# A change to a kernel

A Trainium2 kernel in Tile. Each change is traced through the code before it is run; then its result is given, and at the end why.

## The inputs

From the reference program:

~~~python
D_MODEL = 1024
BATCH = 1
SEQ = 512
DEPTH = 2
N_MIXERS = 2
EPS = 1e-6
NEG_INF = -1e30
HG_HEADS = 8
HG_DK = 128
HG_DV = D_MODEL // HG_HEADS
HG_CHUNK = 64
NSA_HEADS = 16
NSA_KV = 4
NSA_GROUP = NSA_HEADS // NSA_KV
NSA_HD = D_MODEL // NSA_HEADS
CMP_LEN = 32
CMP_STRIDE = 16
SEL_LEN = 64
SEL_TOPK = 16
WINDOW = 512
Q_BLOCK = 32
FORCED_SCORE = 1e4
D_FF = 2816
CONV_W = 3
DEPTH_2 = 1
FFN_RES_WEIGHT = 0.5
CONV_DIM = D_MODEL
CONV_K = 3
GLA_HEADS = 4
GLA_DK = D_MODEL // 2 // GLA_HEADS
GLA_DV = D_MODEL // GLA_HEADS
GLA_QK = GLA_HEADS * GLA_DK
GLA_V = GLA_HEADS * GLA_DV
GATE_RANK = 16
GATE_TAU = 16.0
CHUNK = 64
IN_SIZES = (CONV_DIM, CONV_DIM, CONV_DIM, GLA_QK, GLA_QK, GLA_V, GATE_RANK, GLA_V, D_MODEL, D_MODEL)
IN_COLS = sum(IN_SIZES)
SPLIT_POINTS = tuple(int(s) for s in np.cumsum(IN_SIZES)[:-1])
_drawn_inputs = setup_inputs
def setup_inputs(seed=0):
    out = dict(first_inputs(seed))
    for name, value in second_inputs(seed + 1).items():
        if name != "x":
            out[name + "_2"] = value
    return out
def setup_inputs(seed=0):
    import zlib
    import numpy as np
    out = dict(_drawn_inputs(seed))
    spreads = {}
    factors = {'norm_mix': 4.277,
     'norm_ffn': 4.864,
     'hg_gnorm': 8.0,
     'nsa_cmp_pe': 4.323,
     'ffn_conv_b': 7.454,
     'norm_ffn1_g_2': 5.104,
     'norm_mix_g_2': 2.9,
     'gate_b_2': 4.664,
     'gla_norm_g_2': 96.659,
     'norm_ffn2_g_2': 36.008,
     'final_norm_g_2': 20.286}
    for name, (base, spread) in spreads.items():
        noise = np.random.default_rng([zlib.crc32(name.encode()), seed]).standard_normal(out[name].shape)
        drawn = base * np.exp(spread * noise) if base else spread * noise
        out[name] = __import__('jax').numpy.asarray(drawn.astype(out[name].dtype))
    for name, factor in factors.items():
        out[name] = (out[name] * factor).astype(out[name].dtype)
    return out
~~~

## The kernel

This version passes the check below. Parts that the changes do not touch are left out, as marked.

~~~python
import heapq
from contextlib import ExitStack
import numpy as np
import concourse.bacc as bacc
import concourse.bass as bass
import concourse.tile as tile
from concourse import mybir
from concourse.bass_utils import run_bass_kernel_spmd
from concourse.masks import make_identity
F32 = mybir.dt.float32
F32R = mybir.dt.float32r
I32 = mybir.dt.int32
AF = mybir.ActivationFunctionType
OP = mybir.AluOpType
AX = mybir.AxisListType
# ... lines 16 to 23 left out
RAW_BUFS, HL_BUFS, W2_BUFS = 2, 3, 10
# ... lines 25 to 31 left out
class Weave:
# ... lines 33 to 37 left out
    def spawn(self, gen, delay=0.0):
        task = Task(gen)
        self.n += 1
        heapq.heappush(self.q, (self.t + delay, self.n, task))
        return task
# ... lines 43 to 54 left out
    def pe(self, c):
        self.t += c
        if not self.busy:
            while self.q and self.q[0][0] <= self.t:
                self._run(heapq.heappop(self.q)[2])
    def wait(self, task):
        assert not self.busy
        while not task.done:
            i = next(i for i, e in enumerate(self.q) if e[2] is task)
            self.q[i] = self.q[-1]
            self.q.pop()
            heapq.heapify(self.q)
            if self._run(task):
                i = min((e for e in self.q if e[2] is not task), key=lambda e: (e[0], e[1]))
                self.q.remove(i)
                heapq.heapify(self.q)
                self._run(i[2])
    def wait_in(self, task):
        while not task.done:
            yield None
class Builder:
# ... lines 76 to 78 left out
        self.I = I
        self.out = out
        self.wv = Weave()
# ... lines 82 to 85 left out
    def mark(self, name):
        if MARKS is not None:
            n = self.nc.get_next_instruction_name()
            MARKS.append((int("".join(c for c in str(n) if c.isdigit())), name))
    def t(self, shape, tag, bufs=1, dt=F32):
        self.nm += 1
        return self.sb.tile(shape, dt, name=f"{tag}_{self.nm}", tag=tag, bufs=bufs)
    def big(self, tag, dt=F32):
        return self.t([128, 8, 512], tag, 1, dt)
    def w2(self, dt=F32):
        return self.t([128, 512], "w2", W2_BUFS, dt)
    def pg(self, shape=None):
        self.nm += 1
        return self.ps.tile(shape or [128, 512], F32, name=f"pg_{self.nm}", tag="g", bufs=4)
    def pa(self, i, shape=None):
        self.nm += 1
        return self.ps.tile(shape or [128, 512], F32, name=f"pa{i}_{self.nm}", tag=f"a{i}", bufs=1)
    def w_init(self, blocks):
# ... lines 104 to 108 left out
        self.w_hold = False
        self.w_held = []
# ... lines 111 to 120 left out
    def w_split(self, i, slow=True):
# ... lines 122 to 124 left out
        while i != self.w_split_i:
            yield None
        _, _, nk, _, ncol = self.wb[i]
        raw = self.w_raw.pop(i)
        h = self.t([128, nk, ncol], "wh", HL_BUFS, F32R)
        l = self.t([128, nk, ncol], "wl", HL_BUFS, F32R)
        self.w_hl[i] = (h, l)
        step = max(1, 512 // ncol)
        for k in range(0, nk, step):
            e = min(nk, k + step)
            nc.scalar.activation(h[:, k:e], raw[:, k:e], AF.Copy)
            nc.vector.tensor_tensor(l[:, k:e], raw[:, k:e], h[:, k:e].bitcast(F32), op=OP.subtract)
            if slow:
                yield 1.4
        self.w_split_i += 1
        self.w_dma()
    def w_start(self):
        self.w_dma()
        self.w_dma()
        for i in range(HL_BUFS):
            self.w_task[i] = self.wv.spawn(self.w_split(i))
    def w_get(self, want):
        i = self.w_use_i
        assert self.wb[i][1:] == want[1:] and str(self.wb[i][0]) == str(want[0]), (self.wb[i], want)
        self.w_use_i += 1
        self.wv.wait(self.w_task.pop(i))
        return self.w_hl.pop(i)
    def w_done(self, delay=0.7):
        i = self.w_done_i + HL_BUFS
        self.w_done_i += 1
        if i < len(self.wb):
            if self.w_hold:
# ... lines 157 to 167 stand in the diff
        mm(o, wh, xl, start=False, stop=False)
        mm(o, wl, xh, start=False, stop=last)
    def fm(self, X, jobs, halves=False, kint=False, waits=(), last_delay=0.7):
        xh, xl = X
        got = {}
        parts = HALVES if halves else FULL
        for i, (lo, hi) in enumerate(parts):
            n = hi - lo
            if halves and i < len(waits):
                self.wv.wait(waits[i])
            for jb, (b, ev) in enumerate(jobs):
                if jb not in got:
                    got[jb] = self.w_get(b)
                h, l = got[jb]
                nk, ncol = b[2], b[4]
                mts = [(m, min(128, ncol - m * 128)) for m in range((ncol + 127) // 128)]
                groups = [mts] if kint else [[m] for m in mts]
                for grp in groups:
                    pss = [self.pg() for _ in grp]
                    for k in range(nk):
                        for (m, mw), p in zip(grp, pss):
                            c = slice(m * 128, m * 128 + mw)
                            self.mm3(p[:mw, :n], h[:, k, c], l[:, k, c], xh[:, k, lo:hi], xl[:, k, lo:hi],
                                     k == 0, k == nk - 1)
                            self.wv.pe(3 * n * 0.000424)
                    for (m, mw), p in zip(grp, pss):
                        ev(m, p, lo, hi)
                if i == len(parts) - 1:
                    self.w_done(last_delay if jb == len(jobs) - 1 else 0.7)
    def tm(self, X, jobs, halves=False, waits=()):
# ... lines 198 to 203 left out
        for i, (j, t) in enumerate(order):
            if halves and i % (2 * nj) == 0 and i // (2 * nj) < len(waits):
                self.wv.wait(waits[i // (2 * nj)])
            b, ev = jobs[j]
# ... lines 208 to 211 left out
            p = self.pg()
            for k in range(nk):
                tk = slice(t * 128, t * 128 + 128)
                mm = self.nc.tensor.matmul
                mm(p[:, :n], xh[:, k, tk], h[:, k, :], start=k == 0, stop=False)
                mm(p[:, :n], xh[:, k, tk], l[:, k, :], start=False, stop=False)
                mm(p[:, :n], xl[:, k, tk], h[:, k, :], start=False, stop=k == nk - 1)
                self.wv.pe(3 * n * 0.000424)
            ev(t, p)
            if t == 3:
                self.w_done()
    def split(self, h, l, src, engine="act"):
        if engine == "act":
            self.nc.scalar.activation(h, src, AF.Copy)
        else:
            self.nc.vector.tensor_copy(h, src)
        self.nc.vector.tensor_tensor(l, src, h.bitcast(F32), op=OP.subtract)
    def norm_new(self, double=None):
        self.n_double = double
        self.n_acc = [[self.w2() for _ in range(KT - NPE + 1)] for _ in range(1 if double is None else 2)]
    def norm_add(self, k, lo, hi):
        nc = self.nc
        for i, acc in enumerate(self.n_acc):
            sc = 1.0 if i == 0 else self.n_double[:, k:k + 1]
            x = self.x[:, k, lo:hi]
            if k == 0 or k >= NPE:
                sq = acc[0 if k == 0 else k - NPE + 1]
                nc.scalar.activation(sq[:, lo:hi], x, AF.Square, scale=sc)
            else:
                sq = self.w2()
                nc.scalar.activation(sq[:, lo:hi], x, AF.Square, scale=sc)
                nc.gpsimd.tensor_tensor(acc[0][:, lo:hi], acc[0][:, lo:hi], sq[:, lo:hi], op=OP.add)
    def norm_sum(self, lo, hi, ps, accs):
        mm = self.nc.tensor.matmul
        for j in range(lo // 128, hi // 128):
            c = slice(j * 128, j * 128 + 128)
            for i, acc in enumerate(accs):
                mm(ps[:, c], acc[:, c], self.ones, start=i == 0, stop=i == len(accs) - 1)
                self.wv.pe(0.22)
    def rstd(self, ps, lo, hi):
# ... lines 252 to 254 left out
        sums = ps.rearrange("p (j m) -> p j m", m=128)[:, a:b, 0]
        nc.scalar.activation(r[:, a:b], sums, AF.Sqrt, bias=self.eps, scale=1.0 / D)
        nc.vector.reciprocal(r[:, a:b], r[:, a:b])
        return r
    def bcast(self, ps, r, lo, hi):
        for j in range(lo // 128, hi // 128):
            self.nc.tensor.matmul(ps[:, j * 128:j * 128 + 128], r[:, j:j + 1].to_broadcast([128, 128]),
                                  self.ident, start=True, stop=True)
            self.wv.pe(0.22)
    def norm_outs(self, X, lo, hi, steps):
        nc = self.nc
        pend = None
        for k in range(KT + 1):
# ... lines 268 to 277 left out
            if pend is not None:
                pk, pt, psh = pend
                xl, ph = X[1][:, pk, lo:hi], X[0][:, pk, lo:hi].bitcast(F32)
# ... lines 281 to 286 left out
            if k < KT:
                pend = (k, t1, sh)
    def norm_half(self, X, lo, hi, gs, sh=None, prev=None):
# ... lines 290 to 307 left out
        if prev is not None:
            yield from self.wv.wait_in(prev)
# ... lines 310 to 327 left out
        self.ident = self.t([128, 128], "ident")
# ... lines 329 to 333 left out
    def params(self):
        I, nc = self.I, self.nc
# ... lines 336 to 348 left out
        for gi, g in enumerate(groups):
            n = sum(m for _, m in g)
            st = self.t([128, 128], "pst", 1)
# ... lines 352 to 417 left out
        tiles = []
# ... lines 419 to 444 left out
    def resid(self, first_mt, scale, norm):
        nc = self.nc
        def ev(m, p, lo, hi):
            mt = first_mt + m
            x = self.x[:, mt, lo:hi]
            sc = scale if isinstance(scale, float) else scale[:, mt:mt + 1]
            if scale == 1.0 and isinstance(scale, float):
                nc.vector.tensor_tensor(x, p[:, :hi - lo], x, op=OP.add)
            else:
                nc.vector.scalar_tensor_tensor(x, p[:, :hi - lo], sc, x, op0=OP.mult, op1=OP.add)
            if norm:
                self.norm_add(mt, lo, hi)
        return ev
    def out_proj(self, X, blocks, scale, norm=True, after_half=None, kint_first=True, nhalf=None):
# ... lines 459 to 467 left out
        def ev(m, p, lo, hi):
            base(m, p, lo, hi)
            if m == 1:
                after_half(lo, hi)
        jobs[-1] = (b, ev)
        self.fm(X, jobs, halves=True, last_delay=W_DELAY)
    def norm_to(self, gs, sh=None, double=None, tags=("hTh", "hTl")):
        st = {}
# ... lines 476 to 480 left out
    def next_norm(self, gs, sh=None, tags=("hTh", "hTl")):
        X = self.norm_tiles(tags)
# ... lines 483 to 508 left out
    def hg_core(self, pair, v, o, B, done, gated, gain):
        nc, mm = self.nc, self.nc.tensor.matmul
        par = pair % 2
        st = []
# ... lines 513 to 556 left out
        for a, s in enumerate(st):
# ... lines 558 to 576 left out
            po = self.pa(3)
# ... lines 578 to 610 left out
    def hgrn(self, X, waits):
        nc = self.nc
        w = self.I["hg_w_in"][0]
        blk = lambda c: (w, 0, 8, c, 256)
# ... lines 615 to 617 left out
        def ev_v(i):
            def ev(t, p):
                nc.scalar.activation(v[:, t, i * 256:i * 256 + 256], p[:, :256], AF.Copy)
# ... lines 621 to 625 left out
        def pair_qf(pair, first=False):
            if pair >= 2:
                self.wv.wait(tasks[pair - 2])
            base = (pair % 2) * 6
            def ev_q(m, p, lo, hi):
                nc.scalar.activation(sl(base + m * 3)[:, lo:hi], p[:, :hi - lo], AF.Copy)
# ... lines 632 to 641 left out
            def core():
                if prev is not None:
                    yield from self.wv.wait_in(prev)
# ... lines 645 to 657 left out
        def ev_g(i):
            def ev(m, p, lo, hi):
                h = i * 2 + m
                if h in done:
                    s_ = self.w2()
                    nc.scalar.activation(s_, p, AF.Silu)
                    nc.vector.scalar_tensor_tensor(o[:, h, :], o[:, h, :], gain, s_, op0=OP.mult, op1=OP.mult)
                else:
                    gated.add(h)
                    nc.scalar.activation(o[:, h, :], p, AF.Silu)
# ... lines 668 to 671 left out
        for t in tasks:
            self.wv.wait(t)
# ... lines 674 to 685 left out
    def ffn(self, X, waits, up, down, scale, after, conv=None):
# ... lines 687 to 689 left out
        for r, (a, b) in enumerate(self.ROUNDS):
            self.mark('  up%d' % r)
            mh, ml = self.big("b0", F32R), self.big("b1", F32R)
            for t in range(a, b, 2):
                act = {}
                edge = {}
                def ev_a(m, p, lo, hi):
# ... lines 697 to 703 left out
                    if conv is None:
# ... lines 705 to 708 left out
                    nc.scalar.activation(c[:, lo:hi], p[:, :n], AF.Identity, scale=w(2), bias=cb[:, f:f + 1])
                    for j, d in ((1, 1), (0, 2)):
                        nc.vector.scalar_tensor_tensor(c[:, lo + d:hi], p[:, :n - d], w(j), c[:, lo + d:hi],
                                                       op0=OP.mult, op1=OP.add)
                    if lo:
                        e = edge[m]
                        nc.vector.scalar_tensor_tensor(c[:, lo:lo + 2], e, w(0), c[:, lo:lo + 2],
                                                       op0=OP.mult, op1=OP.add)
                        nc.vector.scalar_tensor_tensor(c[:, lo:lo + 1], e[:, 1:2], w(1), c[:, lo:lo + 1],
                                                       op0=OP.mult, op1=OP.add)
                    elif hi < S:
# ... lines 720 to 722 left out
                def ev_v(m, p, lo, hi):
# ... lines 724 to 726 left out
                    self.split(mh[:, f, lo:hi], ml[:, f, lo:hi], s_[:, lo:hi])
                first = r == 0 and t == a
                self.fm(X, [((up, 0, 8, t * 128, 256), ev_a), ((up, 0, 8, DFF + t * 128, 256), ev_v)],
# ... lines 730 to 732 left out
            self.mark('  dn%d' % r)
            self.out_proj((mh, ml), [(down, a, b - a, i * 256, 256) for i in range(4)], scale,
                          norm=r == len(self.ROUNDS) - 1, after_half=after)
    NSA_COLS = (1792, 2304, 2560, 1024, 1280, 1536, 2048, 0, 256, 512, 768)
    def nsa_tables(self):
        nc = self.nc
        self.E = self.w2()
        nc.gpsimd.iota(self.E, pattern=[[-1, 512]], base=384, channel_multiplier=1,
                       allow_small_or_imprecise_dtypes=True)
        nc.gpsimd.affine_select(self.E, self.E, pattern=[[-1, 512]], compare_op=OP.is_ge, fill=1e33,
                                base=384, channel_multiplier=1)
        self.Ec = self.t([128, 4, 32], "Ec")
        nc.gpsimd.iota(self.Ec, pattern=[[128, 4], [-16, 32]], base=0, channel_multiplier=1,
                       allow_small_or_imprecise_dtypes=True)
        nc.vector.tensor_scalar(self.Ec, self.Ec, -15.5, None, op0=OP.add)
        nc.gpsimd.affine_select(self.Ec, self.Ec, pattern=[[128, 4], [-16, 32]], compare_op=OP.is_ge,
                                fill=1e33, base=-31, channel_multiplier=1)
        self.hm = self.t([128, 4], "hm")
        nc.vector.memset(self.hm, 0.0)
        for i in range(4):
            nc.vector.memset(self.hm[i * 32:i * 32 + 32, i:i + 1], 1.0)
# ... lines 754 to 757 left out
        self.zero = self.t([128, 1], "zero")
        nc.vector.memset(self.zero, 0.0)
        I = self.I
        self.cw1, self.cw2, self.cpe = [], [], []
        small = self.w2()
        for c in range(2):
            w1 = [self.w2().rearrange("p (l o) -> p l o", o=64) for _ in range(2)]
# ... lines 765 to 769 left out
            w2 = small[:64, c * 128:c * 128 + 64]
            nc.scalar.dma_start(w2, I["nsa_cmp_w2"][0, c])
            pe = small[:32, c * 128 + 64:c * 128 + 128]
            nc.scalar.dma_start(pe, I["nsa_cmp_pe"][0, c])
            pp = self.pa(c)
            nc.tensor.transpose(pp[:64, :32], pe, self.ident[:32, :32])
            pt = self.t([128, 32], f"cpe_{c}")
            nc.vector.tensor_copy(pt[0:64], pp[:64, :32])
            nc.scalar.activation(pt[64:128], pp[:64, :32], AF.Copy)
            self.cw1.append(w1)
            self.cw2.append(w2)
            self.cpe.append(pt)
    def nsa_compress(self, U, kcp, vcr):
        nc, mm = self.nc, self.nc.tensor.matmul
        for c in range(2):
            p = self.pa(0)
            for l in range(16):
                rhs = U[:, c].rearrange("p g (n l) -> p l g n", l=16)[:, l]
                mm(p[:64, :128], self.cw1[c][l // 8][:, l % 8, :], rhs, start=l == 0, stop=l == 15)
                self.wv.pe(0.22)
                if l % 4 == 3:
                    yield 0.1
            if c == 0:
                hid = self.w2()[:64, :128]
                nc.scalar.activation(hid, p[:64, :128], AF.Silu)
            else:
                hid = self.w2()
                nc.scalar.activation(hid[:64].rearrange("p (g i n) -> p g i n", g=4, i=4),
                                     p[:64, :128].rearrange("p (g n) -> p g n", g=4)[:, :, None, :]
                                     .to_broadcast([64, 4, 4, 32]), AF.Silu)
            yield 1.0
            p2 = self.pa(1)
            if c == 0:
# ... lines 803 to 809 stand in the diff
                    self.wv.pe(0.43)
                pv = p2[:, :256].rearrange("p (g d) -> p g d", g=4)
                nc.scalar.activation(vcr[:, :, 0:64], pv, AF.Copy)
                nc.vector.tensor_tensor(vcr[:, :, 64:128], pv, vcr[:, :, 0:64].bitcast(F32), op=OP.subtract)
    def nsa(self, X, waits):
        nc, mm, wv = self.nc, self.nc.tensor.matmul, self.wv
        w = self.I["nsa_w_in"][0]
        blk = lambda c: (w, 0, 8, c, 48 if c == 2560 else 256)
        slope = [2.0 ** (-8.0 * (h + 1) / 16) for h in range(16)]
        V = self.t([128, 2, 4, 4, 128], "b0", 1, F32R)
        K = self.t([128, 2, 4, 512], "b1", 1, F32R)
# ... lines 821 to 827 stand in the diff
                pv = p[:, :256].rearrange("p (g d) -> p g d", g=4)
                nc.scalar.activation(V[:, br, t, :, 0:64], pv, AF.Copy)
                nc.vector.tensor_tensor(V[:, br, t, :, 64:128], pv, V[:, br, t, :, 0:64].bitcast(F32),
                                        op=OP.subtract)
            return ev
        def ev_gate(m, p, lo, hi):
            gf = self.w2()
            nc.scalar.activation(gf[:48], p[:48], AF.Sigmoid)
            pt = self.pa(0)
            for t in range(4):
                nc.tensor.transpose(pt[:, t * 48:t * 48 + 48], gf[:48, t * 128:t * 128 + 128], self.ident[:48, :48])
                wv.pe(0.11)
            nc.vector.tensor_copy(gt.rearrange("p t c -> p (t c)"), pt[:, :192])
            g0 = gt[:, 0].rearrange("p (h c) -> p h c", c=3)[:, :, 0]
            nc.vector.tensor_scalar(g0, g0, self.tm0, None, op0=OP.mult)
        def ev_c(c):
            def ev(m, p, lo, hi):
                pv = p.rearrange("p (n l) -> p n l", l=16)
                for e in range(2):
                    r = slice(e * 64, e * 64 + 64)
                    g = m * 2 + e
                    uv = U[:, c, g].rearrange("p (n l) -> p n l", l=16)
                    pe = self.cpe[c][r]
                    nc.vector.tensor_tensor(uv[0:64], pv[r], pe[:, None, 0:16].to_broadcast([64, 32, 16]), op=OP.add)
                    nc.vector.tensor_tensor(uv[64:128, 0:31], pv[r, 1:32],
                                            pe[:, None, 16:32].to_broadcast([64, 31, 16]), op=OP.add)
            return ev
        def ev_k(br):
            def ev(m, p, lo, hi):
                e0, e1 = m * 2, m * 2 + 1
                tmp = self.w2(F32R)
                nc.scalar.activation(K[0:64, br, e0], p[0:64], AF.Copy)
                nc.vector.tensor_tensor(K[64:128, br, e0], p[0:64], K[0:64, br, e0].bitcast(F32), op=OP.subtract)
                nc.scalar.activation(tmp[64:128], p[64:128], AF.Copy)
# ... lines 862 to 871 stand in the diff
        self.fm(X, [(blk(1024), ev_c(0))])
        self.fm(X, [(blk(1280), ev_c(1))])
# ... lines 874 to 967 stand in the diff
                np_ = max(n, 256)
                if t == 0:
                    p01 = self.pg()
                    p = p01[:, 0:256]
                elif t == 1:
                    p = p01[:, 256:512]
                else:
                    p = self.pg()
                tk = slice(t * 128, t * 128 + 128)
# ... lines 977 to 999 stand in the diff
                for j in range(t + 1):
                    nc.tensor.transpose(pA[:, j, t * 128:t * 128 + 128], pa[t][:, j * 128:j * 128 + 128], self.ident)
# ... lines 1002 to 1008 stand in the diff
                pB = self.pa(1 + jj, [128, 2, 256])
                for j in (jj * 2, jj * 2 + 1):
                    for t in range(2 if j < 3 else 1):
                        tt = 2 + t if j < 3 else 3
                        nc.tensor.transpose(pB[:, j % 2, (tt - 2) * 128:(tt - 2) * 128 + 128],
                                            pa[tt][:, j * 128:j * 128 + 128], self.ident)
                        wv.pe(0.11)
                if jj == 0:
                    nc.scalar.activation(h_[:, 0:2], pB, AF.Copy)
                    nc.vector.tensor_tensor(l_[:, 0:2], pB, h_[:, 0:2].bitcast(F32), op=OP.subtract)
                else:
                    for (j, c) in ((2, slice(0, 256)), (3, slice(128, 256))):
# ... lines 1021 to 1026 stand in the diff
            if br == 0:
                po[h] = self.pa(3) if h % 2 == 0 else self.pg()
            p = po[h]
            for X_, lo, nj in ((PTA[b], 0, 2), (PTB[b], 256, 4)):
                for j in range(nj):
                    vv = V[:, br, j, g, :]
                    for i in range(2):
                        mm(p[:, lo:lo + 256], vv, X_[i][:, j, :], start=br == 0 and lo == 0 and j == 0 and i == 0,
                           stop=False)
                    wv.pe(0.22)
            if br == 1:
                ph, pl = cmpP[g]
                vv = cmpV[g][:, h % 4, :]
                mm(p, vv, ph, start=False, stop=False)
                mm(p, vv, pl, start=False, stop=True)
                wv.pe(0.43)
                r = slice((h % 2) * 64, (h % 2) * 64 + 64)
                tmp = self.w2()
# ... lines 1045 to 1073 stand in the diff
            self.split(oh[:, k, :], ol[:, k, :], Q[:, k, :])
        return oh, ol
    HY = dict(cb=0, cc=1024, cu=2048, q=3072, k=3584, v=4096, lr=5120, r=5136, ga=6160, gb=7184)
    def hy_blocks(self):
        I = self.I
        w = I["w_in_2"][0]
        sec = lambda n, c=256: (w, 0, 8, n, c)
        H = self.HY
        out = [sec(H["v"] + i * 256) for i in range(4)]
        out += [sec(H["lr"], 16)]
        for i in range(2):
            out += [sec(H["q"] + i * 256), sec(H["k"] + i * 256)]
        out += [sec(H["r"] + i * 256) for i in range(4)]
        for i in range(4):
            out += [sec(H["cc"] + i * 256), sec(H["cu"] + i * 256), sec(H["cb"] + i * 256)]
        self.wc = [(I["w_out_conv_2"][0], 0, 8, i * 256, 256) for i in range(4)]
# ... lines 1090 to 1095 left out
    def gla_consts(self):
        nc = self.nc
        self.gcont = self.t([128, 1024], "hmask")
        f = self.w2()[:, :128]
# ... lines 1100 to 1104 left out
        for i in range(2):
# ... lines 1106 to 1110 left out
            self.gm.append(m[:, None, :].to_broadcast([128, 4, 128]))
        self.one = self.t([128, 1], "one")
        nc.vector.memset(self.one, 1.0)
        self.rmask = self.w2()
        nc.vector.memset(self.rmask, 1.0)
        nc.vector.memset(self.rmask.rearrange("p (c t) -> p c t", t=64)[:, :, 0:1], 0.0)
        self.gwu = self.w2()
        nc.scalar.dma_start(self.gwu[:16], self.I["gate_w_up_2"][0])
    def gla_core(self, h, q, k, glr, v, o):
        nc, mm, wv = self.nc, self.nc.tensor.matmul, self.wv
        c8 = lambda ap: ap.rearrange("p (c t) -> p c t", t=64)
        c4 = lambda ap: ap.rearrange("p (c t) -> p c t", t=128)
        p = self.pa(0)
        mm(p, self.gwu[:16, h * 128:h * 128 + 128], glr[:16], start=True, stop=True)
        wv.pe(0.86)
        z, e = self.w2(), self.w2()
        nc.scalar.activation(z, p, AF.Identity, bias=self.P("gate_b_2", h, 1))
        nc.scalar.activation(e, z, AF.Abs)
        nc.scalar.activation(e, e, AF.Exp, scale=-1.0)
        nc.scalar.activation(e, e, AF.Ln, bias=self.one)
        nc.vector.tensor_scalar(z, z, 0.0, 1.0 / 16, op0=OP.min, op1=OP.mult)
        nc.vector.scalar_tensor_tensor(z, e, -1.0 / 16, z, op0=OP.mult, op1=OP.add)
        yield 3.0
        b = e
        nc.vector.tensor_tensor_scan(b, self.rmask, z, 0.0, op0=OP.mult, op1=OP.add)
        E1, E2 = z, self.w2()
        nc.vector.tensor_tensor(c8(E2), c8(b), c8(b)[:, :, 31:32].to_broadcast([128, 8, 64]), op=OP.subtract)
        nc.scalar.activation(E1, E2, AF.Exp)
        nc.scalar.activation(E2, E2, AF.Exp, scale=-1.0)
        nc.vector.tensor_tensor(E1, q, E1, op=OP.mult)
        nc.vector.tensor_tensor(E2, k, E2, op=OP.mult)
        yield 2.0
        eb = self.w2()
        nc.scalar.activation(eb, b, AF.Exp)
        bl = self.t([128, 8], "bl", 2)
        nc.vector.tensor_copy(bl, c8(b)[:, :, 63])
        nc.vector.tensor_tensor(c8(b), bl[:, :, None].to_broadcast([128, 8, 64]), c8(b), op=OP.subtract)
        nc.scalar.activation(b, b, AF.Exp)
# ... lines 1149 to 1152 left out
        yield 2.0
        sc = eb
        nc.gpsimd.memset(sc, 0.0)
        for i, (ks, qs) in enumerate(((E2, E1), (k, q))):
            p = self.pa(i, [128, 4, 128])
            for c in range(4):
                cc = slice(c * 128, c * 128 + 128)
                mm(p[:, c, :], ks[:, cc], qs[:, cc], start=True, stop=True)
# ... lines 1161 to 1167 left out
        nc.vector.tensor_tensor(kp[:, :, 0], kp[:, :, 0], dp[:, :, 1:2].to_broadcast([128, 4, 64]), op=OP.mult)
        nc.vector.tensor_tensor(qp[:, :, 1], qp[:, :, 1], dp[:, :, 0:1].to_broadcast([128, 4, 64]), op=OP.mult)
        yield 2.5
        pt = self.pa(0)
# ... lines 1172 to 1192 left out
        for dv in range(2):
            po = self.pa(2 + dv)
# ... lines 1195 to 1222 left out
    def hybrid(self, X, waits, after):
        nc, mm, wv = self.nc, self.nc.tensor.matmul, self.wv
        H = self.HY
        w = self.I["w_in_2"][0]
        blk = lambda c, n=256: (w, 0, 8, c, n)
        v = self.t([128, 4, 1024], "b0")
        o = self.big("b1")
        qk = self.big("b2")
        R = self.big("b3")
        def ev_v(i):
            def ev(t, p):
                nc.scalar.activation(v[:, t, i * 256:i * 256 + 256], p[:, :256], AF.Copy)
            return ev
        self.tm(X, [(blk(H["v"] + i * 256), ev_v(i)) for i in range(2)], halves=True, waits=waits)
# ... lines 1237 to 1242 left out
        def ev_cp(slot, sc):
            def ev(m, p, lo, hi):
                nc.scalar.activation(qk[:, slot + m, :], p, AF.Copy, scale=sc)
# ... lines 1246 to 1253 left out
        core = wv.spawn(cores(), 1.0)
        def ev_r(i):
            def ev(m, p, lo, hi):
                nc.scalar.activation(R[:, i * 2 + m, :], p, AF.Silu)
# ... lines 1258 to 1260 left out
        wv.wait(core)
# ... lines 1262 to 1318 left out
    def final_half(self, lo, hi, ot):
# ... lines 1320 to 1330 left out
        for j in range(lo // 128, hi // 128):
            for i in range(2):
# ... lines 1333 to 1336 left out
                nc.scalar.activation(ot[:, j, i * 512:i * 512 + 512], p.rearrange("p k t -> p (k t)"), AF.Copy,
                                     scale=r[:, j:j + 1])
# ... lines 1339 to 1341 left out
        I = self.I
# ... lines 1343 to 1360 left out
        I = self.I
# ... lines 1362 to 1389 left out
    def build(self, stop=99):
        nc, wv = self.nc, self.wv
# ... lines 1392 to 1402 left out
        X, after, tasks = self.next_norm(self.gs("norm_mix", 0, 1), self.m(0, 0))
        for lo, hi in HALVES:
# ... lines 1405 to 1408 left out
        begin, st = self.norm_to(self.gs("norm_ffn", 0, 4), self.m(0, 3), tags=("b2", "b3"))
# ... lines 1410 to 1417 left out
        def begin1():
            wv.wait(t1)
# ... lines 1420 to 1426 left out
        begin, st = self.norm_to(self.gs("norm_ffn", 1, 4), self.m(1, 3))
# ... lines 1428 to 1430 left out
        I = self.I
# ... lines 1432 to 1439 left out
        if stop == 4:
            for t in self.st2["tasks"]:
                wv.wait(t)
            return self.dump()
        begin, st = self.norm_to(self.P("norm_mix_g_2"))
# ... lines 1445 to 1462 left out
        for t in tasks:
            wv.wait(t)
def build(tc, I, out, stop=99):
# ... lines 1466 to 1470 left out
    I = {}
    feed = {}
    for n, a in arrays.items():
        I[n] = nc.dram_tensor(f"in_{n}_dram", a.shape, mybir.dt.from_np(a.dtype), kind="ExternalInput").ap()
# ... lines 1475 to 1480 left out
~~~

## The check

Each version is built for the chip and then run in the instruction-level simulator with its race detector on. The run must end, and the outputs must be finite and agree with the reference within bounds. A version can fail by a data race, a semaphore race, a deadlock, NaN or inf, wrong values, a read of memory that it has not written, or a refusal by the build. The simulator fills memory that was never written with NaN and refuses most reads of bytes that still belong to an earlier tile. Tile gives a tile its slot at its first write; tiles of one tag take their slots in the order in which the code first writes them, while other ready work may be reordered; a deadlock over slots is found when the kernel is built.

## Change 1, to the kernel above

~~~diff
--- before.py
+++ after.py
@@ -157,11 +157,11 @@
                 self.w_held.append(i)
             else:
                 self.w_task[i] = self.wv.spawn(self.w_split(i), delay)
-    def w_release(self):
-        self.w_hold = False
-        for i in self.w_held:
+    def w_release(self, n=None):
+        self.w_hold = n is not None
+        for i in self.w_held[:n]:
             self.w_task[i] = self.wv.spawn(self.w_split(i), 0.7)
-        self.w_held = []
+        self.w_held = self.w_held[n:] if n else []
     def mm3(self, o, wh, wl, xh, xl, first, last):
         mm = self.nc.tensor.matmul
         mm(o, wh, xh, start=first, stop=False)
@@ -803,7 +803,7 @@
                 mm(p2[:64, :128], self.cw2[0], hid, start=True, stop=True)
                 self.wv.pe(0.22)
                 nc.scalar.activation(kcp[0:64], p2[:64, :128], AF.Copy)
-                nc.vector.tensor_tensor(kcp[64:128], p2[:64, :128], kcp[0:64].bitcast(F32), op=OP.subtract)
+                nc.scalar.activation(kcp[64:128], p2[:64, :128], AF.Copy)
             else:
                 for g in range(4):
                     mm(p2[:, g * 64:g * 64 + 64], hid[:64, g * 128:g * 128 + 128], self.cw2[1], start=True, stop=True)
@@ -821,7 +821,7 @@
         Q = self.big("b2")
         U = self.t([128, 2, 4, 512], "b3")
         gt = self.t([128, 4, 48], "gt")
-        kcp = self.t([128, 128], "kcp", 1, F32R)
+        kcp = self.t([128, 128], "kcp")
         vcr = self.t([128, 4, 128], "w2", W2_BUFS, F32R)
         def ev_v(br):
             def ev(t, p):
@@ -862,10 +862,6 @@
                 nc.vector.tensor_tensor(K[64:128, br, e1], p[64:128], tmp[64:128].bitcast(F32), op=OP.subtract)
                 nc.vector.tensor_copy(K[0:64, br, e1], tmp[64:128])
             return ev
-        def ev_q(i):
-            def ev(m, p, lo, hi):
-                nc.scalar.activation(Q[:, i * 2 + m, :], p, AF.Copy, scale=-0.125)
-            return ev
         nc.gpsimd.memset(U[64:128, :, :, 496:512], 0.0)
         self.tm(X, [(blk(1792), ev_v(0)), (blk(2304), ev_v(1))], halves=True, waits=waits)
         self.fm(X, [(blk(2560), ev_gate)])
@@ -874,94 +870,74 @@
         comp = wv.spawn(self.nsa_compress(U, kcp, vcr), 1.5)
         self.fm(X, [(blk(1536), ev_k(0))])
         self.fm(X, [(blk(2048), ev_k(1))])
-        for i in range(4):
-            self.w_hold = i == 3
-            self.fm(X, [(blk(i * 256), ev_q(i))])
-        wv.wait(comp)
-        scr = [self.t([128, 2048], tag, HL_BUFS) for tag in ("wh", "wl")]
-        self.mark('nsa-att')
-        ring = [self.big("hTh", F32R), self.big("hTl", F32R)]
-        slot = lambda i: ring[i // 8][:, i % 8, :]
-        PTA = [[slot(12 + b * 2 + i).rearrange("p (j t) -> p j t", j=2) for i in range(2)] for b in range(2)]
-        b3 = self.big("b3", F32R)
-        PTB = [[b3[:, (b * 2 + i) * 2:(b * 2 + i) * 2 + 2, :].rearrange("p a (j t) -> p (a j) t", j=2)
-                for i in range(2)] for b in range(2)]
-        for b in range(2):
-            for i in range(2):
-                nc.gpsimd.memset(PTA[b][i][:, 1, 0:128].bitcast(F32), 0.0)
-                nc.gpsimd.memset(PTB[b][i][:, 3, 0:128].bitcast(F32), 0.0)
-        qA, qB = {}, {}
+        cmpT = {}
+        def cmp_probs(g):
+            bias = self.w2()
+            bv = bias.rearrange("p (t h n) -> p t h n", t=4, h=4)
+            for i in range(4):
+                nc.gpsimd.tensor_scalar(bv[:, :, i], self.Ec, slope[g * 4 + i], 0.0, op0=OP.mult, op1=OP.add)
+            p = self.pa(0)
+            for t in range(4):
+                for i in range(4):
+                    h = g * 4 + i
+                    r = slice((h % 2) * 64, (h % 2) * 64 + 64)
+                    c = t * 128 + i * 32
+                    mm(p[:, c:c + 32], Q[r, h // 2, t * 128:t * 128 + 128], kcp[r, g * 32:g * 32 + 32],
+                       start=True, stop=True)
+                    wv.pe(0.06)
+            z = self.w2()
+            z3 = z.rearrange("p (a n) -> p a n", n=32)
+            nc.vector.tensor_tensor(z, p, bias, op=OP.add)
+            mn = self.t([128, 16], "cst", 4)
+            nc.vector.tensor_reduce(mn, z3, AX.X, OP.min)
+            yield 1.0
+            nc.vector.tensor_tensor(z3, z3, mn[:, :, None].to_broadcast([128, 16, 32]), op=OP.subtract)
+            nc.scalar.activation(z, z, AF.Exp, scale=-1.0)
+            yield 1.5
+            se = self.t([128, 16], "cst", 4)
+            nc.vector.tensor_reduce(se, z3, AX.X, OP.add)
+            nc.vector.reciprocal(se, se)
+            gv = gt.rearrange("p t (h c) -> p t h c", c=3)[:, :, g * 4:g * 4 + 4, 0]
+            sv = se.rearrange("p (t h) -> p t h", t=4)
+            nc.vector.tensor_tensor(sv, sv, gv, op=OP.mult)
+            yield 0.5
+            nc.vector.tensor_tensor(z3, z3, se[:, :, None].to_broadcast([128, 16, 32]), op=OP.mult)
+            yield 1.0
+            p = self.pa(1)
+            for t in range(4):
+                nc.tensor.transpose(p[:, t * 128:t * 128 + 128], z[:, t * 128:t * 128 + 128], self.ident)
+                wv.pe(0.11)
+            cmpT[g] = self.w2()
+            nc.scalar.activation(cmpT[g], p, AF.Copy)
+        qA, qB, qslots = {}, {}, []
         def pack(h):
-            i = h % 6
-            A, B_ = slot(i * 2), slot(i * 2 + 1)
+            A, B_ = qslots[h % 6]
             r = slice((h % 2) * 64, (h % 2) * 64 + 64)
             o = slice(64 - (h % 2) * 64, 128 - (h % 2) * 64)
             src = Q[r, h // 2, :]
             nc.scalar.activation(A[r], src, AF.Copy)
-            nc.vector.tensor_copy(A[o], A[r])
+            nc.gpsimd.tensor_copy(A[o], A[r])
             nc.vector.tensor_tensor(B_[r], src, A[r].bitcast(F32), op=OP.subtract)
-            nc.vector.tensor_copy(B_[o], B_[r])
+            nc.gpsimd.tensor_copy(B_[o], B_[r])
             qA[h], qB[h] = A, B_
-        cmpP, cmpV = {}, {}
-        def cmp_scores(g):
-            st = scr[1][:, 1280:1792]
-            for i in range(4):
-                h = g * 4 + i
-                p = self.pg()
-                kc = kcp[:, g * 32:g * 32 + 32]
-                mm(p[:32], kc, qA[h], start=True, stop=False)
-                mm(p[:32], kc, qB[h], start=False, stop=True)
-                wv.pe(0.43)
-                nc.scalar.activation(st[i * 32:i * 32 + 32], p[:32], AF.Copy)
-            return st
-        def cmp_soft(g, st):
-            p = self.pg()
-            for t in range(4):
-                nc.tensor.transpose(p[:, t * 128:t * 128 + 128], st[:, t * 128:t * 128 + 128], self.ident)
-                wv.pe(0.11)
-            z = scr[0][:, 1280:1792]
-            zv = z.rearrange("p (t h n) -> p t h n", t=4, h=4)
-            pv = p.rearrange("p (t h n) -> p t h n", t=4, h=4)
-            for i in range(4):
-                nc.vector.scalar_tensor_tensor(zv[:, :, i], self.Ec, slope[g * 4 + i], pv[:, :, i],
-                                               op0=OP.mult, op1=OP.add)
-            z3 = z.rearrange("p (a n) -> p a n", n=32)
-            mn = self.t([128, 16], "cst", 4)
-            nc.vector.tensor_reduce(mn, z3, AX.X, OP.min)
-            nc.vector.tensor_tensor(z3, z3, mn[:, :, None].to_broadcast([128, 16, 32]), op=OP.subtract)
-            nc.scalar.activation(z, z, AF.Exp, scale=-1.0)
-            se = self.t([128, 16], "cst", 4)
-            nc.vector.tensor_reduce(se, z3, AX.X, OP.add)
-            nc.vector.reciprocal(se, se)
-            gv = gt.rearrange("p t (h c) -> p t h c", c=3)[:, :, g * 4:g * 4 + 4, 0]
-            nc.vector.tensor_tensor(se.rearrange("p (t h) -> p t h", t=4), se.rearrange("p (t h) -> p t h", t=4),
-                                    gv, op=OP.mult)
-            nc.vector.tensor_tensor(z3, z3, se[:, :, None].to_broadcast([128, 16, 32]), op=OP.mult)
-            return z
-        def cmp_fin(g, z):
-            p = self.pg()
-            for t in range(4):
-                nc.tensor.transpose(p[:, t * 128:t * 128 + 128], z[:, t * 128:t * 128 + 128], self.ident)
-                wv.pe(0.11)
-            ph, pl = self.w2(F32R), self.w2(F32R)
-            self.split(ph, pl, p)
-            vp = self.t([128, 4, 128], "w2", W2_BUFS, F32R)
-            nc.vector.tensor_tensor(vp, vcr[:, g, None, :].to_broadcast([128, 4, 128]).bitcast(F32),
-                                    self.hm[:, :, None].to_broadcast([128, 4, 128]), op=OP.mult)
-            cmpP[g], cmpV[g] = (ph, pl), vp
         NTc = self.t([128, 2, 512], "hmask")
+        def bias_of(h):
+            nc.gpsimd.tensor_scalar(NTc[:, h % 2, :], self.E, slope[h], 0.0, op0=OP.mult, op1=OP.add)
+        def packs():
+            for h in range(4):
+                pack(h)
+                if h < 2:
+                    bias_of(h)
+                yield 1.5
         units = [(h, br) for h in range(16) for br in range(2)]
-        NT, P_, po = {}, {}, {}
+        n_units = len(units)
+        scr, P_, stat, po = [], {}, {}, {}
         def qk(u):
             h, br = units[u]
             g = h // 4
-            if br == 0:
-                NT[h] = NTc[:, h % 2, :]
-                nc.gpsimd.tensor_scalar(NT[h], self.E, slope[h], 0.0, op0=OP.mult, op1=OP.add)
             mn = self.t([128, 4], "mn", 3)
             se = self.t([128, 4], "se", 3)
-            f = self.t([128, 4], "pf", 3)
-            pa = []
+            zs = scr[u % 3]
             p01 = None
             for t in range(4):
                 n = t * 128 + 128
@@ -977,23 +953,23 @@
                 mm(p[:, :np_], qA[h][:, tk], K[:, br, g, :np_], start=True, stop=False)
                 mm(p[:, :np_], qB[h][:, tk], K[:, br, g, :np_], start=False, stop=True)
                 wv.pe(np_ * 0.00085)
-                z = scr[u % 2][:, (0, 128, 384, 768)[t]:(128, 384, 768, 1280)[t]]
-                nc.vector.tensor_tensor_reduce(z[:, :n], p[:, :n], NT[h][:, 384 - 128 * t:512], 1.0, 3e38,
+                z = zs[t]
+                nc.vector.tensor_tensor_reduce(z, p[:, :n], NTc[:, h % 2, 384 - 128 * t:512], 1.0, 3e38,
                                                op0=OP.add, op1=OP.min, accum_out=mn[:, t:t + 1])
-                nc.scalar.activation(z[:, :n], z[:, :n], AF.Exp, scale=-1.0, bias=mn[:, t:t + 1],
-                                     accum_out=se[:, t:t + 1])
-                pa.append(z)
-            gv = gt[:, :, h * 3 + 1 + br]
-            for a in (0, 2):
-                nc.vector.reciprocal(f[:, a:a + 2], se[:, a:a + 2])
-                nc.vector.tensor_tensor(f[:, a:a + 2], f[:, a:a + 2], gv[:, a:a + 2], op=OP.mult)
+                nc.scalar.activation(z, z, AF.Exp, scale=-1.0, bias=mn[:, t:t + 1], accum_out=se[:, t:t + 1])
+            stat[u] = se
+        def scale(u):
+            h, br = units[u]
+            se = stat.pop(u)
+            f = self.t([128, 4], "pf", 3)
+            nc.vector.reciprocal(f, se)
+            nc.vector.tensor_tensor(f, f, gt[:, :, h * 3 + 1 + br], op=OP.mult)
             for t in range(4):
-                n = t * 128 + 128
-                nc.gpsimd.tensor_scalar(pa[t][:, :n], pa[t][:, :n], f[:, t:t + 1], self.zero,
-                                        op0=OP.mult, op1=OP.add)
-            P_[u] = pa
+                z = scr[u % 3][t]
+                nc.gpsimd.tensor_scalar(z, z, f[:, t:t + 1], self.zero, op0=OP.mult, op1=OP.add)
+        PTA, PTB = [], []
         def tr(u):
-            pa = P_.pop(u)
+            pa = scr[u % 3]
             b = u % 2
             pA = self.pa(0, [128, 2, 256])
             for t in range(2):
@@ -1002,7 +978,7 @@
                     wv.pe(0.11)
             h_, l_ = PTA[b]
             for (j, c) in ((0, slice(0, 256)), (1, slice(128, 256))):
-                nc.vector.tensor_copy(h_[:, j, c], pA[:, j, c])
+                nc.scalar.activation(h_[:, j, c], pA[:, j, c], AF.Copy)
                 nc.vector.tensor_tensor(l_[:, j, c], pA[:, j, c], h_[:, j, c].bitcast(F32), op=OP.subtract)
             h_, l_ = PTB[b]
             for jj in range(2):
@@ -1021,6 +997,14 @@
                         nc.scalar.activation(h_[:, j, c], pB[:, j - 2, c], AF.Copy)
                         nc.vector.tensor_tensor(l_[:, j, c], pB[:, j - 2, c], h_[:, j, c].bitcast(F32),
                                                 op=OP.subtract)
+        cmpP, cmpV = {}, {}
+        def cmp_split(g):
+            ph, pl = self.w2(F32R), self.w2(F32R)
+            self.split(ph, pl, cmpT.pop(g))
+            vp = self.t([128, 4, 128], "w2", W2_BUFS, F32R)
+            nc.gpsimd.tensor_tensor(vp, vcr[:, g, None, :].to_broadcast([128, 4, 128]).bitcast(F32),
+                                    self.hm[:, :, None].to_broadcast([128, 4, 128]), op=OP.mult)
+            cmpP[g], cmpV[g] = (ph, pl), vp
         def pv(u):
             h, br = units[u]
             g, b = h // 4, u % 2
@@ -1045,29 +1029,67 @@
                 nc.scalar.activation(tmp[64:128], p[0:64], AF.Copy)
                 nc.vector.tensor_tensor(Q[r, h // 2, :], tmp[64:128], p[64:128], op=OP.add)
                 del po[h]
-        for h in range(4):
-            pack(h)
-        st = cmp_scores(0)
-        z = cmp_soft(0, st)
-        qk(0)
-        cmp_fin(0, z)
-        n = len(units)
-        pend = {}
-        for u in range(n):
+        def ev_q(i):
+            def ev(m, p, lo, hi):
+                nc.scalar.activation(Q[:, i * 2 + m, :], p, AF.Copy, scale=-0.125)
+                if i == 3 and m == 0:
+                    qk(0)
+            return ev
+        side = []
+        for i in range(4):
+            self.w_hold = i >= 2
+            if i == 3:
+                for task in side:
+                    wv.wait(task)
+                for tag in ("wh", "wl"):
+                    scr.append(self.t([128, 2048], tag, HL_BUFS))
+                cuts = ((0, 128), (128, 384), (384, 768), (768, 1280))
+                a, b = scr
+                scr[:] = [[a[:, x:y] for x, y in cuts], [b[:, x:y] for x, y in cuts],
+                          [a[:, 1280 + x:1280 + y] for x, y in cuts[:3]] + [b[:, 1280:1792]]]
+            self.fm(X, [(blk(i * 256), ev_q(i))])
+            if i == 1:
+                wv.wait(comp)
+                b3 = self.big("b3", F32R)
+                qslots += [(b3[:, j * 2, :], b3[:, j * 2 + 1, :]) for j in range(4)]
+                side.append(wv.spawn(packs(), 0.5))
+                side.append(wv.spawn(cmp_probs(0), 0.5))
+                side.append(wv.spawn(cmp_probs(1), 4.0))
+            elif i > 1:
+                side.append(wv.spawn(cmp_probs(i), 0.5))
+        self.w_release(1)
+        self.mark('nsa-att')
+        ra, rb = self.big("hTh", F32R), self.big("hTl", F32R)
+        for b in range(2):
+            PTB.append([ra[:, (b * 2 + i) * 2:(b * 2 + i) * 2 + 2, :].rearrange("p a (j t) -> p (a j) t", j=2)
+                        for i in range(2)])
+            PTA.append([rb[:, b * 2 + i, :].rearrange("p (j t) -> p j t", j=2) for i in range(2)])
+            for i in range(2):
+                nc.gpsimd.memset(PTA[b][i][:, 1, 0:128].bitcast(F32), 0.0)
+                nc.gpsimd.memset(PTB[b][i][:, 3, 0:128].bitcast(F32), 0.0)
+        qslots += [(rb[:, 4 + j * 2, :], rb[:, 5 + j * 2, :]) for j in range(2)]
+        scale(0)
+        qk(1)
+        tr(0)
+        scale(1)
+        qk(2)
+        wv.wait(side[-1])
+        cmp_split(0)
+        for u in range(n_units):
             h, br = units[u]
-            g = h // 4
-            if u + 1 < n:
-                qk(u + 1)
-            tr(u)
-            if h + 4 < 16 and br == 1:
+            if u + 2 < n_units:
+                scale(u + 2)
+            if u + 3 < n_units:
+                if br == 0 and h + 2 < 16:
+                    bias_of(h + 2)
+                qk(u + 3)
+            pv(u)
+            if h % 4 == 0 and br == 0 and h:
+                cmp_split(h // 4)
+            if u + 1 < n_units:
+                tr(u + 1)
+            if br == 0 and h + 4 < 16:
                 pack(h + 4)
-            if u >= 1:
-                pv(u - 1)
-            if g < 3 and h % 4 == 3 and br == 1:
-                pend["z"] = cmp_soft(g + 1, cmp_scores(g + 1))
-            if g > 0 and h % 4 == 0 and br == 0:
-                cmp_fin(g, pend.pop("z"))
-        pv(n - 1)
         self.w_release()
         oh, ol = self.big("hTh", F32R), self.big("hTl", F32R)
         for k in range(KT):
~~~

### Trace

1. The hunks in order.
- `w_release(n)`: releases only the first n held weight splits and keeps the hold on; tags `wh`, `wl`, `HL_BUFS` = 3.
- `nsa_compress`: `kcp[64:128]` becomes a plain copy of `p2[:64, :128]` instead of the residual.
- `kcp` becomes F32, [128, 128].
- The old `ev_q` is removed.
- Main hunk: new generator `cmp_probs` (pa0, pa1, `w2`, `cst`), `pack` reads `qslots` and copies on GpSimd, `bias_of`, `packs`; `cmp_scores`, `cmp_soft`, `cmp_fin` go.
- `qk`: z from `scr[u % 3]`, bias from `NTc[:, h % 2]`; scaling moves to `scale(u)`.
- `tr`: reads `scr[u % 3]`; the `h_` copy moves to ScalarE.
- `cmp_split`: splits `cmpT[g]`, builds `vp` on GpSimd.
- Driver: Q projection loop with side tasks, `b3`, `hTh`, `hTl` re-cut, new pipeline order.

2. Weight slots. Number the Q blocks q0 to q3 and the following blocks n0, n1, n2. Each `w_done` concerns the block three ahead. `w_done` of q0 spawns q3, of q1 spawns n0, of q2 and q3 (`w_hold = i >= 2`) hold n1 and n2. At i = 3 the `wh` tag holds q3, n0 and the slot q2 frees; `scr` takes that one, likewise in `wl`. `qk(0)` at m = 0 writes `a`, whose slot needs q2 released; q2's matmuls precede q3's, so no cycle. `w_release(1)` spawns n1, which takes q3's slot after q3's last matmul. n2 is spawned by the final `w_release()`, where `[:None]` takes all and `w_hold` turns False. Three live tiles per tag at most: count closes.

3. `scr` cuts. a[0:1280], b[0:1280], third set a[1280:1408], a[1408:1664], a[1664:2048], b[1280:1792]. Widths 128, 256, 384, 512 equal n for t = 0..3; all inside 2048 and disjoint.

4. Reuse of `scr[u % 3]`. `qk(u + 3)` writes `scr[u % 3]` in trip u; `tr(u)` read it in trip u − 1 (or the prologue for u = 0). `scale(u + 2)` follows `qk(u + 2)` of trip u − 1 and precedes `tr(u + 2)` in trip u + 1. Trip 28 issues `qk(31)`, trip 29 `scale(31)`, trip 30 `tr(31)`, trip 31 `pv(31)`. `pv(u)` reads `PTA[u % 2]` before `tr(u + 2)` rewrites it.

5. Bias slots. Trip u = 2h writes `bias_of(h + 2)` into slot h % 2; the last reader for head h is `qk(2h + 1)`, issued in trip 2h − 2. `qk(2h + 3)` reads head h + 1, the other slot. First read for head h + 2 is `qk(2h + 4)` in trip 2h + 1. Heads 0 and 1 come from `packs`, finished by `wv.wait(task)` at i = 3 before `qk(0)`.

6. Q slots. `qslots` has 4 pairs from `b3` at i = 1, two more from `rb[:, 4:8]`; `PTA` uses `rb[:, 0:4]`, `PTB` uses `ra[:, 0:8]`. Trip 0 packs head 4 into pair 4; trip 4 packs head 6 into pair 0, head 0 long finished. Head h + 4 is first read in trip 2h + 5. `b3` replaces `U` after `wv.wait(comp)`. `pv` overwrites `Q[r, h // 2]` after `pack(h)`; `cmp_probs(3)` is waited before trip 0. The GpSimd copies are SBUF to SBUF between partition starts 0 and 64; the Trainium skill does not say whether that shift is refused, so this stays a small build risk.

7. `w2` count, limit 10. The listed holders: `E`, `vcr`, four `cmpT` = 6. `cmp_split(0)` adds `ph`, `pl`, `vp` = 9, then `cmpT[0]` dies = 8, `tmp` = 9. In trip 8, `cmp_split(1)` follows `pv(8)`, and group 0's three tiles were last read in `pv(7)`. Tables `cw1` and `small` die with `comp`. `cmp_probs(2)`, spawned after i = 2, is drained at i = 3. Tiles held from omitted lines cannot be counted.

8. `cmp_probs` matmuls, run by hand for g = 0, t = 0, with `p = self.pa(0)`, one [128, 512] fp32 tile, one 2 KiB bank:
- i = 0: h = 0, r = 0:64, `mm(p[:, 0:32], Q[0:64, 0, 0:128], kcp[0:64, 0:32])`.
- i = 1: h = 1, r = 64:128, `mm(p[:, 32:64], Q[64:128, 0, 0:128], kcp[64:128, 0:32])`.
- i = 2: r = 0:64, columns 64:96; i = 3: r = 64:128, columns 96:128.
The last trip, t = 3, i = 3, writes columns 480:512 from rows 64:128. Values: columns are disjoint, each has `start=True, stop=True`, which clears bits and not data, and `kcp` holds the same rows in both halves, so the sums match the old layout (t, h, n).

9. Are those writes ordered? The contraction is 64 deep and operands start alternately at partition 0 and 64. The Trainium skill, TensorE: Matmul & The Clock Gate, states that the row tile follows the operands' start partition and that matmuls in distinct row groups run concurrently, starting a few ns apart; program-order start and end does not remove the overlap. All sixteen write partitions 0 to 127 of the same bank. The Trainium skill, PSUM — Partial Sum Buffer, states that two TensorE writes from different row tiles of one tiling mode into one bank and quadrant collide, with an error at 4 or more fp32 columns, and that software must synchronise them. Here each writes 32 columns. Between i = 0 and i = 1 there is only `wv.pe(0.06)`, a trace-time call; the column ranges are disjoint, so no data dependency links them, and Tile gives two TensorE instructions queue order only. The removed `cmp_scores` used full 128-row operands (`kc`, `qA[h]`) with a separate `pg()` tile per head. The new pair is an unsynchronised bank conflict, in every group g.

10. Remaining places. `tr(0)` uses pa0 while `cmp_probs(3)` may be pending: that task, spawned at delay 0.5, writes and reads its pa0 tile (`tensor_tensor(z, p, bias)`) within one segment before the first `yield`, but `wv.pe` inside `tr` can run it between two transposes into `pA`. Its pa0 tile then waits for `pA` to be released, while the later transposes into `pA` sit behind it in trace order. Timing: `qk(1)` advances 0.22 + 0.22 + 0.33 + 0.44 = 1.2, past 0.5, so the first segment runs inside `qk(1)`, before `tr(0)`. Its pa1 segment could fall inside a `pB` fill, depending on the omitted `_run`; a slot deadlock is possible, not shown. `vp` on GpSimd reads SBUF only. The PE `wv.pe` amounts affect no value.

11. Weighing. Indices, slots and values close in steps 2 to 8. The slot cycle of step 10 and the GpSimd partition shift would appear at build but are not established by printed lines. The row-tile conflict of step 9 arises on every schedule, first at `cmp_probs(0)` between i = 0 and i = 1. The forecast is a PSUM bank conflict reported as a race, with a build refusal or deadlock as lesser alternatives.

Verdict before the run: it fails with a data race (chance of passing: 17 in 100).

### Result

The version failed with a data race.

~~~text
PsumBankConflict: PSUM bank conflict (core 0): PE WRITE(pa0_925_7283) and the earlier PE WRITE(pa0_925_7283) both use PSUM bank 4, partitions 0-31, and nothing orders them: the earlier instruction is PE instruction #4276 and engine PE is only synchronized with PE instructions through #4200. PSUM collision: two Tensor Engine matmuls from different row tiles (stationary operands at SBUF partitions 0 and 64, tiling mode 64x128) write the same PSUM bank quadrant (partitions 0-127 and 0-127) without ordering. The PE array runs different row tiles of one tiling mode concurrently; on trn2 this is NRT error 1004 (PSUM_COLLISION) at 4 or more fp32 columns per matmul and silently wrong sums at 1-2 columns.
Prior Instruction I-7284 :  PE Matmult out=[dt.float32@pa0_925_7283_set:[[512, 128], [1, 32]]] in=[dt.float32@kcp_847_6470_set:[[128, 64], [1, 32]], dt.float32@b2_844_6467_set:[[4096, 64], [1, 128]]] start_tensor_calc=True stop_tensor_calc=True tile_size=(64, 128) tile_position=(0, 0) 
Current Instruction I-7285 :  PE Matmult out=[dt.float32@pa0_925_7283_set+32:[[512, 128], [1, 32]]] in=[dt.float32@kcp_847_6470_set+8192:[[128, 64], [1, 32]], dt.float32@b2_844_6467_set+262144:[[4096, 64], [1, 128]]] start_tensor_calc=True stop_tensor_calc=True tile_size=(64, 128) tile_position=(64, 0) 
~~~

## Trying a fix

Step 9 found this fault. The message's `pa0_925_7283` is the tile `p` of `cmp_probs`; I-7284 and I-7285 are its writes for i = 0 and i = 1, at offsets 0 and 32 of bank 4, from row tiles 0 and 64. Each row tile needs its own PSUM tile.

~~~diff
--- before.py
+++ after.py
@@ -877,5 +877,5 @@
             for i in range(4):
                 nc.gpsimd.tensor_scalar(bv[:, :, i], self.Ec, slope[g * 4 + i], 0.0, op0=OP.mult, op1=OP.add)
-            p = self.pa(0)
+            ps = [self.pa(0), self.pa(2)]
             for t in range(4):
                 for i in range(4):
@@ -883,10 +883,12 @@
                     r = slice((h % 2) * 64, (h % 2) * 64 + 64)
                     c = t * 128 + i * 32
-                    mm(p[:, c:c + 32], Q[r, h // 2, t * 128:t * 128 + 128], kcp[r, g * 32:g * 32 + 32],
+                    mm(ps[h % 2][:, c:c + 32], Q[r, h // 2, t * 128:t * 128 + 128], kcp[r, g * 32:g * 32 + 32],
                        start=True, stop=True)
                     wv.pe(0.06)
             z = self.w2()
             z3 = z.rearrange("p (a n) -> p a n", n=32)
-            nc.vector.tensor_tensor(z, p, bias, op=OP.add)
+            for e in range(2):
+                ze, pe, be = [a.rearrange("p (a e n) -> p a e n", e=2, n=32)[:, :, e] for a in (z, ps[e], bias)]
+                nc.vector.tensor_tensor(ze, pe, be, op=OP.add)
             mn = self.t([128, 16], "cst", 4)
             nc.vector.tensor_reduce(mn, z3, AX.X, OP.min)
~~~

Even heads write only `pa(0)` and odd heads only `pa(2)`, so no bank receives both row tiles; the next group's writes wait for the vector reads. The two additions read exactly the written columns and fill all of `z`. Four `g` and four `a` banks still make eight. The new risk is a task taking `pa(2)` inside `tr`; by step 10's timing that segment runs in `qk(1)`. A hidden fault in the `w2` count or the GpSimd copies remains the larger doubt. Chance of passing: 75 in 100.

The patched version passed the check.

The pass confirms that one PSUM tile per row tile removes the conflict; the patched version was not run on a chip. The patch cures the fault and adds no wait between the two row tiles. It gives up one vector add over all of `z` for two strided ones, and `cmp_probs` now also takes `pa(2)`. The printed `qk` and `pv` matmuls use full 128-row operands and need no such change.

## Why change 1 failed

The two writes share no column, and Tile gives two TensorE instructions queue order only. The rule that decides the case is in the message and in the Trainium skill, PSUM — Partial Sum Buffer: two row tiles of one tiling mode may not write one bank quadrant unsynchronised. At 32 columns a chip would be harmed too (not run). Before the change, `cmp_scores` was protected by its 128-row operands and a separate `pg()` tile per head.

The trace in hindsight. Step 9 decided it, on the pair that step 8 laid out. The failing version was built and ran, which settles two doubts for the build: the GpSimd copy between partition starts 0 and 64 (step 6) was accepted, and no slot cycle (steps 2, 7, 10) was found. The patched version keeps that copy, takes `pa(2)` as well, and passed, so no slot cycle arose there either. Step 7's count and step 10's interleaving rested on left-out lines, as both said. Step 10's placing of the first segment inside `qk(1)`, on which the forecast of the try also leans, assumed in addition that the omitted `_run` does not set the clock back.

To carry over. When a change makes matmuls contract over fewer than 128 rows with operands that start at different partitions, list each matmul's row tile and its output's bank and quadrants. Writes from different row tiles of one tiling mode into one bank quadrant need a wait or an explicit drain between them; without one they can go to different banks, which two PSUM tiles live together give. Disjoint columns of one bank do not separate them.
